# A change to a kernel

A Trainium2 kernel in raw Bass. Each change is traced through the code before it is run; then its result is given, and at the end why.

## The inputs

From the reference program:

~~~python
D_MODEL = 2048
BATCH = 1
SEQ = 256
DEPTH = 2
MIX = D_MODEL
HALF = MIX // 2
HEAD_DIM = 128
N_HEADS = HALF // HEAD_DIM
POOL_WINDOWS = (2, 4, 8, 16)
POOL_GROUPS = len(POOL_WINDOWS)
POOL_GW = HALF // POOL_GROUPS
MOBA_BLOCK = 256
MOBA_TOPK = 3
MOBA_Q_CHUNK = 64
DSA_TOPK_MAX = 256
DSA_IDX_HEADS = 8
DSA_IDX_DIM = 64
DSA_Q_CHUNK = 128
CONV_WIDTH = 31
N_EVEN = (DEPTH + 1) // 2
N_ODD = DEPTH // 2
EVEN_WIDTHS = (HALF, HALF, HALF, HALF, MIX)
EVEN_IN = 4 * HALF + MIX
ODD_WIDTHS = (HALF, HALF, HALF, DSA_IDX_HEADS * DSA_IDX_DIM, DSA_IDX_HEADS, DSA_IDX_DIM, HALF, HALF, MIX)
ODD_IN = 5 * HALF + DSA_IDX_HEADS * DSA_IDX_DIM + DSA_IDX_HEADS + DSA_IDX_DIM + MIX
EPS = 1e-6
NEG_INF = -1e30
kernel_name = 'hybrid_pool_moba_dsa_conformer_trunk'
_drawn_inputs = setup_inputs
def setup_inputs(seed: int = 0) -> dict:
    key = jax.random.key(seed)
    ks = jax.random.split(key, 18)
    f32 = jnp.float32
    def nrm(k, shape, s):
        return jax.random.normal(k, shape, f32) * s
    return {
        'x': nrm(ks[0], (BATCH, SEQ, D_MODEL), 1.0),
        'c': nrm(ks[1], (BATCH, D_MODEL), 1.0),
        'norm_g': 1.0 + nrm(ks[2], (DEPTH, D_MODEL), 0.02),
        'ada_w': nrm(ks[3], (DEPTH, D_MODEL, 3 * D_MODEL), 0.5 * D_MODEL ** -0.5),
        'ada_b': nrm(ks[4], (DEPTH, 3 * D_MODEL), 0.02),
        'w_out': nrm(ks[5], (DEPTH, MIX, D_MODEL), MIX ** -0.5),
        'ev_w_in': nrm(ks[6], (N_EVEN, D_MODEL, EVEN_IN), D_MODEL ** -0.5),
        'pool_w': nrm(ks[7], (N_EVEN, POOL_GROUPS, POOL_GW, POOL_GW), POOL_GW ** -0.5),
        'pool_scale': 1.0 + nrm(ks[8], (N_EVEN, HALF), 0.1),
        'moba_qn': 1.0 + nrm(ks[9], (N_EVEN, HEAD_DIM), 0.02),
        'moba_kn': 1.0 + nrm(ks[10], (N_EVEN, HEAD_DIM), 0.02),
        'od_w_in': nrm(ks[11], (N_ODD, D_MODEL, ODD_IN), D_MODEL ** -0.5),
        'dsa_qn': 1.0 + nrm(ks[12], (N_ODD, HEAD_DIM), 0.02),
        'dsa_kn': 1.0 + nrm(ks[13], (N_ODD, HEAD_DIM), 0.02),
        'conv_w': nrm(ks[14], (N_ODD, CONV_WIDTH, HALF), CONV_WIDTH ** -0.5),
        'conv_b': nrm(ks[15], (N_ODD, HALF), 0.02),
        'conv_ln_g': 1.0 + nrm(ks[16], (N_ODD, HALF), 0.02),
        'conv_ln_b': nrm(ks[17], (N_ODD, HALF), 0.02),
    }
def setup_inputs(seed=0):
    import zlib
    import numpy as np
    out = dict(_drawn_inputs(seed))
    spreads = {}
    factors = {'norm_g': 5.089,
     'ada_b': 2.986,
     'pool_scale': 3.602,
     'moba_qn': 8.0,
     'moba_kn': 8.0,
     'dsa_qn': 8.0,
     'dsa_kn': 8.0,
     'conv_b': 8.0,
     'conv_ln_g': 8.0,
     'conv_ln_b': 8.0}
    for name, (base, spread) in spreads.items():
        noise = np.random.default_rng([zlib.crc32(name.encode()), seed]).standard_normal(out[name].shape)
        drawn = base * np.exp(spread * noise) if base else spread * noise
        out[name] = __import__('jax').numpy.asarray(drawn.astype(out[name].dtype))
    for name, factor in factors.items():
        out[name] = (out[name] * factor).astype(out[name].dtype)
    return out
~~~

## The kernel

This version passes the check below. Parts that the changes do not touch are left out, as marked.

~~~python
from contextlib import ExitStack
import concourse.bass as bass
from concourse import mybir
F32 = mybir.dt.float32
F32R = mybir.dt.float32r
ALU = mybir.AluOpType
ACT = mybir.ActivationFunctionType
AX_X = mybir.AxisListType.X
P = 128
D_MODEL = 2048
SEQ = 256
HALF = D_MODEL // 2
KC = D_MODEL // P
HC = HALF // P
QT = SEQ // P
# ... lines 16 to 20 left out
IDX_DIM = 64
CONV_WIDTH = 31
PAD = CONV_WIDTH - 1
KEYS = P + SEQ
U0, Q0, V0, G0, O0 = 0, 8, 24, 32, 48
AB1, QI1, KW1, Q1, V1, G1, O1 = 64, 80, 84, 85, 101, 109, 125
N_SLABS = 141
AHEAD = 2
PIECE = 1024
UNITS = D_MODEL // P
# ... lines 31 to 41 stand in the diff
C_PSC = C_ADAB + len(PIECES) * HC
C_QK = C_PSC + HC
C_CW = C_QK + 4
C_CB = C_CW + HC * CONV_WIDTH
C_LG = C_CB + HC
C_LB = C_LG + HC
N_PAR = C_LB + HC
def units_at(w):
    first = 4 * UNITS
    for w0, w1, rate in UNIT_RATES:
        if w0 <= w < w1:
            return first + rate * (w - w0), rate
        first += rate * (w1 - w0)
    return None, 0
def conv_plan():
    ops = [(2 * m + s, k) for m in range(HC // 2) for k in range(CONV_WIDTH) for s in range(2)]
    plan, n = {}, 0
    for w0, w1, taps in ((72, 86, 7), (86, 94, 8), (94, 98, 3), (98, 101, 8), (101, 102, 4), (102, 104, 7),
# ... lines 60 to 66 stand in the diff
def build(nc, xT, params, pool_w, w_slabs, ada_units, x1_dram, outT):
    ctx = ExitStack()
    with ctx:
        def sb(name, shape, dt=F32):
            return ctx.enter_context(nc.sbuf_tensor(name, shape, dt))
        def sem(name):
            return ctx.enter_context(nc.semaphore(name))
        raw = sb("raw", [P, 4, 8, P])
        whi = sb("whi", [P, 4, 8, P], F32R)
        wlo = sb("wlo", [P, 4, 8, P], F32R)
        ada = sb("ada", [P, 4, PIECE])
        acc = sb("acc", [P, 2, PIECE])
        hhi = sb("hhi", [P, KC, SEQ], F32R)
        hlo = sb("hlo", [P, KC, SEQ], F32R)
        ghi = sb("ghi", [P, KC, SEQ], F32R)
        glo = sb("glo", [P, KC, SEQ], F32R)
        X = sb("X", [P, KC, SEQ])
        V = sb("V", [P, QT, HALF])
        Y = sb("Y", [P, HC, SEQ])
        U = sb("U", [P, HC, PAD + SEQ])
        T = sb("T", [P, 2, SEQ])
        SG = sb("SG", [P, 2, SEQ])
        SP = sb("SP", [P, 2, KEYS])
        PTs = sb("PTs", [P, 2, KEYS])
        PD = sb("PD", [P, 2, QT, P])
        KD = sb("KD", [P, QT, P])
        D = sb("D", [P, KEYS])
        MK = sb("MK", [P, KEYS])
        DS = sb("DS", [P, 2, KEYS])
        ident = sb("ident", [P, P])
        ones = sb("ones", [P, P])
        QI = sb("QI", [P, IDX_HEADS // 2, SEQ])
        KW = sb("KW", [P, SEQ])
# ... lines 100 to 105 left out
        hgain = sb("hgain", [P, KC])
# ... lines 107 to 114 left out
        qgain = sb("qgain", [P, 2])
        rc = sb("rc", [P, 16])
        psum = [ctx.enter_context(nc.psum_tensor(f"bank{i}", [P, 512], F32)) for i in range(8)]
        Z, S, PT, O, M, XB = psum[0:2], psum[2:4], psum[4], psum[5], psum[6], psum[7]
        VX = V[:].rearrange("p a (b t) -> p (a b) t", t=SEQ)
        PW = V[:].rearrange("p a (b c) -> p (a b) c", c=512).rearrange("p g (k n) -> p g k n", k=2)
# ... lines 121 to 126 left out
        lo_done = sem("lo_done")
        pe_half = sem("pe_half")
        z_free = [sem(f"z_free{i}") for i in range(2)]
        ada_done = sem("ada_done")
        acc_zero = sem("acc_zero")
        mod_sum = sem("mod_sum")
# ... lines 133 to 137 left out
        act_seq = sem("act_seq")
        sq_done = sem("sq_done")
        stat_done = sem("stat_done")
        var_ready = sem("var_ready")
        root_done = sem("root_done")
# ... lines 143 to 148 stand in the diff
        hlo_done = sem("hlo_done")
        qk_stat = sem("qk_stat")
        tanh_done = sem("tanh_done")
        gated = sem("gated")
        ghi_done, glo_done = sem("ghi_done"), sem("glo_done")
# ... lines 154 to 170 left out
        def run(eng, w0, w1, step):
            with eng.Fori(0, (w1 - w0) // 2) as t:
                step(w0, t)
                step(w0 + 1, t)
            if (w1 - w0) % 2:
                step(w1 - 1, None)
        def now(w, t):
            return w if t is None else w + 2 * t
        def half_slot(w, half):
            return (2 * w + half) % 4
        def half_uses(w, half, t):
            n = (2 * w + half) // 4 + 1
            return n if t is None else n + t
        def x_written(eng, layer, count):
            last = (O0, O1)[layer] + count - 1
# ... lines 186 to 192 stand in the diff
            return w // 2 if t is None else w // 2 + t
        @block.sync
        def _(sp):
            sp.sem_inc(lo_done, 4)
            sp.sem_inc(ada_done, 4)
            sp.dma_start(par[:], params).then_inc(par_in, 16)
            sp.dma_start(X[:], xT).then_inc(x_in, 16)
            def load_units(n, count, t):
                for u in range(count):
                    slot = (n + u) % 4
                    unit = n + u if t is None else n + u + 4 * t
                    sp.wait_ge(ada_done, unit + 1)
                    sp.dma_start(ada[:, slot, :], ada_units[bass.ds(unit, 1)].rearrange("a p n -> p (a n)"))\
                      .then_inc(ada_in[slot], 16)
            def load_slab(w, t):
                for half in range(2):
                    slot = half_slot(w, half)
                    sp.wait_ge(lo_done, 2 * now(w, t) + half + 1)
# ... lines 211 to 228 stand in the diff
                    run(sp, w0, w1, step)
        @block.gpsimd
        def _(pool):
            n = [0]
            def own(ins):
                n[0] += 1
                ins.then_inc(pool_self, 1)
                pool.wait_ge(pool_self, n[0])
            pool.memset(acc[:, 0, :], 0.0).then_inc(acc_zero, 1)
            pool.memset(acc[:, 1, :], 0.0).then_inc(acc_zero, 1)
            pool.memset(tab[:], 1.0).then_inc(const, 1)
            pool.memset(ones[:], 1.0).then_inc(const, 1)
            own(pool.memset(ident[:], 0.0))
            pool.affine_select(out=ident[:], in_=ident[:], compare_op=ALU.not_equal, fill=1.0, base=0,
                               pattern=[[-1, P]], channel_multiplier=1).then_inc(const, 1)
            pool.memset(U[:, :, 0:PAD], 0.0).then_inc(const, 1)
# ... lines 245 to 251 left out
            def clear(piece):
                pool.wait_ge(mod_sum, piece - 1)
                pool.memset(acc[:, piece % 2, :], 0.0).then_inc(acc_zero, 1)
# ... lines 255 to 304 left out
            pool.wait_ge(z_free[KW1 % 2], KW1 // 2 + 2)
# ... lines 306 to 319 left out
        def _(act):
            act.sem_inc(pe_half, 4)
            n = [0]
            def own(ins):
                n[0] += 1
                ins.then_inc(act_seq, 1)
                act.wait_ge(act_seq, n[0])
            def hi(w, t, halves=(0, 1)):
                for half in halves:
                    slot = half_slot(w, half)
                    act.wait_ge(raw_in[slot], 16 * half_uses(w, half, t))
                    act.wait_ge(pe_half, 2 * now(w, t) + half + 1)
                    act.activation(whi[:, slot], raw[:, slot], ACT.Copy).then_inc(hi_done, 1)
            def product(w, t):
                act.wait_ge(pe_half, 2 * now(w, t) + 2 + 4)
# ... lines 335 to 337 left out
            def square_x(i, j):
                if i >= 2:
                    act.wait_ge(stat_done, i - 1)
                act.activation(T[:, i % 2, :], X[:, j, :], ACT.Square).then_inc(sq_done, 1)
            def upper_h(layer, chunks):
                for j in chunks:
                    col = HC * H_PIECE[layer][j // GROUP] + GROUP + j % GROUP
                    act.wait_ge(xr_done, KC * layer + j + 1)
                    act.activation(hhi[:, j, :], X[:, j, :], ACT.Identity, bias=mod[:, col:col + 1])\
# ... lines 347 to 352 stand in the diff
                               Z[w % 2][:, 0:SEQ], ACT.Copy, scale=gain)
                act.activation(T[:, w % 2, :], Z[w % 2][:, 0:SEQ], ACT.Square).then_inc(z_free[w % 2], 1)
            def evict_v(w, v0, layer):
                pair = (w - v0) // 2
                if (w - v0) % 2:
                    product(w, None)
                    act.activation(V[:, :, 2 * P * pair:2 * P * (pair + 1)],
                                   Z[(v0 + pair) % 2][:].rearrange("p (a b) -> p a b", a=QT), ACT.Copy)\
                       .then_inc(z_free[(v0 + pair) % 2], 2)
            def tanh_gate(w, t, g0, layer):
# ... lines 363 to 366 left out
                act.activation(T[:, w % 2, :], Z[w % 2][:, 0:SEQ], ACT.Tanh, scale=0.5).then_inc(tanh_done, 1)
            def round_gated(w, t, g0, layer):
                c = now(w, t) - g0
                act.wait_ge(gated, KC * layer + c + 1)
                act.activation(ghi[:, bass.ds(c, 1), :].rearrange("p a t -> p (a t)"), SG[:, w % 2, :],
                               ACT.Copy).then_inc(ghi_done, 1)
# ... lines 373 to 376 left out
            def attend(layer, i):
# ... lines 378 to 387 left out
                if 0 <= i - 1 < HC:
# ... lines 389 to 392 left out
                    act.activation(PTs[:, a % 2, :], PT[:, 0:KEYS], ACT.Copy).then_inc(pt_copied, 1)
                if 0 <= i - 2 < HC:
                    a = HC * layer + i - 2
                    act.wait_ge(pv_done, a + 1)
                    act.activation(X[:, i - 2, :], O[:, 0:SEQ], ACT.Copy).then_inc(o_copied, 1)
# ... lines 398 to 404 left out
            def pool_evict(g):
                act.wait_ge(pool_mm, g + 1)
                for o in range(2):
                    j = 2 * g + o
                    act.activation(Y[:, j, :], PT[:, o * SEQ:(o + 1) * SEQ], ACT.Copy,
                                   scale=par[:, C_PSC + j:C_PSC + j + 1]).then_inc(pool_out, 1)
# ... lines 411 to 413 left out
            act.activation(ctmp[:], par[:, C_C:C_C + KC], ACT.Exp, scale=-1.0).then_inc(cexp, 1)
            for l in range(2):
                own(act.activation(qgain[:, l:l + 1], par[:, C_QK + 2 * l:C_QK + 2 * l + 1], ACT.Copy,
                                   scale=float(P) ** -0.5))
            act.activation(lnh[:], par[:, C_LG:C_LG + 2 * HC], ACT.Copy, scale=0.5).then_inc(act_seq, 1)
            n[0] += 1
            act.wait_ge(x_in, 16)
            for j in range(KC):
                square_x(j, j)
# ... lines 423 to 444 stand in the diff
            pool_evict(2)
            run(act, 18, V0, lambda w, t: step_qk(w, t, Q0, "k", 0))
            for w in range(V0, G0 + 5):
                hi(w + AHEAD, None)
                if w < G0:
                    evict_v(w, V0, 0)
                else:
                    tanh_gate(w, None, G0, 0)
                if w == V0:
                    pool_evict(3)
                    root(1, 2 * KC)
                attend(0, w - V0 - 3)
                if w > G0:
# ... lines 458 to 460 left out
            def square_new(j, t):
                w = O0 + j
                act.wait_ge(z_free[w % 2], bank_uses(w, t) + 2)
# ... lines 464 to 488 left out
            hi(70, None)
            upper_h(1, range(14, 16))
            def step_ab(w, t):
                hi(w + AHEAD, t)
                product(w, t)
                pair = (w - AB1) // 2
                if w % 2 == 0:
                    if t is not None or pair > 0:
                        act.wait_ge(u_done, pair if t is None else pair + t)
                    act.activation(T[:, 0, :], Z[0][:, 0:SEQ], ACT.Copy, scale=0.5).then_inc(z_free[0], 1)
                else:
                    act.activation(T[:, 1, :], Z[1][:, 0:SEQ], ACT.Tanh, scale=0.5).then_inc(z_free[1], 1)
# ... lines 501 to 507 stand in the diff
                    act.wait_ge(u_done, pair - 1)
                for out, s, func in ((half_a, 2 * pair, ACT.Copy), (tanh_b, 2 * pair + 1, ACT.Tanh)):
                    read = act.activation(out, wide(s), func, scale=0.5)
                    if pair < 2:
                        read.then_inc(z_free[pair], 2)
                    else:
                        read.then_inc(s_read, 1)
            hi(73, None)
            step_ab(72, None)
            step_ab(73, None)
            run(act, 74, QI1, step_ab)
            def step_qi(w, t):
                hi(w + AHEAD, t)
                product(w, t)
                act.activation(QI[:, bass.ds(now(w, t) - QI1, 1), :].rearrange("p a t -> p (a t)"),
                               Z[w % 2][:, 0:SEQ], ACT.Copy).then_inc(z_free[w % 2], 1)
# ... lines 524 to 526 left out
            act.activation(KW[:], Z[KW1 % 2][:, 0:SEQ], ACT.Copy).then_inc(z_free[KW1 % 2], 1)
            step_qk(85, None, Q1, "q", 1)
            for w in range(86, 94):
# ... lines 530 to 534 left out
                act.activation(SP[:, hh % 2, :], S[hh % 2][:, 0:KEYS], ACT.Relu,
                               scale=float(IDX_DIM) ** -0.5).then_inc(relu, 1)
            run(act, 94, V1, lambda w, t: step_qk(w, t, Q1, "k", 1))
            def normed(chunks):
                for j in chunks:
                    act.wait_ge(ln_mul, j + 1)
                    act.activation(U[:, j, 0:SEQ], Y[:, j, :], ACT.Tanh, bias=lnh[:, HC + j:HC + j + 1],
                                   scale=lnh[:, j:j + 1])
                    act.activation(Y[:, j, :], Y[:, j, :], ACT.Identity,
                                   bias=par[:, C_LB + j:C_LB + j + 1],
                                   scale=par[:, C_LG + j:C_LG + j + 1]).then_inc(ln_act, 1)
            for w in range(V1, 117):
# ... lines 547 to 558 left out
                if w == 111:
                    act.wait_ge(ln_sub, 1)
                    act.activation(U[:, :, 0:SEQ], Y[:], ACT.Square).then_inc(ln_sq, 1)
                if w in (115, 116):
                    normed(range(2 * (w - 115), 2 * (w - 114)))
            for w in (117, 118):
                step_g(w, None, G1, 1)
                normed(range(2 * (w - 115), 2 * (w - 114)))
            run(act, 119, O1, lambda w, t: step_g(w, t, G1, 1))
            round_gated(O1 - 1, None, G1, 1)
            hi(O1 + AHEAD, None)
            run(act, O1 + 1, N_SLABS - AHEAD, lambda w, t: hi(w + AHEAD, t))
        @block.tensor
        def _(pe):
# ... lines 573 to 581 stand in the diff
                for half in range(2):
                    s = half_slot(w, half)
                    pe.wait_ge(lo_done, 2 * now(w, t) + half + 1 + 4)
                    for k in range(8):
                        c = 8 * half + k
                        if gated_last is not None and c >= KC - 2:
                            pe.wait_ge(glo_done, gated_last - KC + c + 1)
                        mm(out, whi[:, s, k, :], ahi[:, c, :], start=(c == 0), stop=False)
                        mm(out, whi[:, s, k, :], alo[:, c, :], start=False, stop=False)
                        last = mm(out, wlo[:, s, k, :], ahi[:, c, :], start=False, stop=(c == KC - 1))
                        if between is not None and c < KC - 1:
# ... lines 593 to 609 stand in the diff
                slab(w, t, ghi, glo)
            def by_token(bank, chunk, first, last):
                for q in range(QT):
                    ins = mm(bank[:, q:q + 1], chunk[:, q * P:(q + 1) * P], ones[:, 0:1],
                             start=(first and q == 0), stop=last, skip_group_check=True)
                return ins
            def x_stat(i, runtime=None):
                pe.wait_ge(sq_done, (i if runtime is None else runtime) + 1)
                by_token(M, T[:, i % 2, :], i % KC == 0, i % KC == KC - 1).then_inc(stat_done, 1)
            def spread_token(i):
                pe.wait_ge(diag_ready, i + 1)
                for q in range(QT):
                    ins = mm(XB[:, q * P:(q + 1) * P], ones[:], KD[:, q, :], start=True, stop=True)
                ins.then_inc(spread, 1)
            def reduce_piece(p):
                pe.wait_ge(ada_done, UNITS * (p + 1) + 4)
# ... lines 626 to 629 left out
                for j in range(HC):
                    ins = mm(O[:, j:j + 1], acc[:, p % 2, j * P:(j + 1) * P], ones[:, 0:1],
                             start=True, stop=True)
                ins.then_inc(mod_sum, 1)
            def qk_stats(w, t, q0):
                pe.wait_ge(z_free[w % 2], bank_uses(w, t) + 2)
                for q in range(QT):
                    ins = mm(M[:, bass.ds(q * KC + now(w, t) - q0, 1)], T[:, w % 2, q * P:(q + 1) * P],
                             ones[:, 0:1], start=True, stop=True)
                ins.then_inc(qk_stat, 1)
            def pool_product(g):
# ... lines 641 to 643 left out
                for o in range(2):
                    for k in range(2):
                        ins = mm(PT[:, o * SEQ:(o + 1) * SEQ], PW[:, g, k, o * P:(o + 1) * P],
                                 Y[:, 2 * g + k, :], start=(k == 0), stop=(k == 1))
                ins.then_inc(pool_mm, 1)
            def slab_v(w, v0):
                pair, second = (w - v0) // 2, (w - v0) % 2
                b = (v0 + pair) % 2
                bank = Z[b]
                if not second:
                    pe.wait_ge(z_free[b], (v0 + 1 - b) // 2 + 1 + 2 * (pair // 2))
                for half in range(2):
                    s = half_slot(w, half)
                    pe.wait_ge(lo_done, 2 * w + half + 1 + 4)
                    for k in range(4):
                        c = 8 * second + 4 * half + k
                        upper, lower = flat(whi[:, s, 2 * k:2 * k + 2, :]), flat(wlo[:, s, 2 * k:2 * k + 2, :])
                        for q in range(QT):
                            out, tokens = bank[:, q * SEQ:(q + 1) * SEQ], slice(q * P, (q + 1) * P)
                            mm(out, hhi[:, c, tokens], upper, start=(c == 0 and q == 0), stop=False,
                               skip_group_check=True)
                            mm(out, hlo[:, c, tokens], upper, start=False, stop=False, skip_group_check=True)
                            last = mm(out, hhi[:, c, tokens], lower, start=False, stop=(c == KC - 1),
                                      skip_group_check=True)
                    last.then_inc(pe_half, 1)
            def attend(layer, v0, w):
                i = w - v0 - 3
                if 0 <= i + 1 < HC:
# ... lines 672 to 675 left out
                    for q in range(QT):
                        ins = mm(M[:, q * P:(q + 1) * P], ones[:], KD[:, q, :], start=True, stop=True)
# ... lines 678 to 688 left out
                if 0 <= i - 1 < HC:
# ... lines 690 to 695 left out
                    for out, keys, q in ((0, 0, 0), (P, P, 1), (2 * P, 2 * P, 1)):
                        ins = mm(PT[:, out:out + P], SP[:, a % 2, keys:keys + P], PD[:, a % 2, q, :],
                                 start=True, stop=True)
                    ins.then_inc(pt_done, 1)
                if 0 <= i - 2 < HC:
# ... lines 701 to 703 left out
                    pe.wait_ge(z_free[b], (v0 + 1 - b) // 2 + 1 + 2 * (h // 4 + 1))
# ... lines 705 to 710 left out
            def logits(hh):
                c, p0 = hh // 2, IDX_DIM * (hh % 2)
                keys = KW if p0 == 0 else KI
                if hh == 0:
                    pe.wait_ge(z_free[KW1 % 2], KW1 // 2 + 2)
                    pe.wait_ge(s_read, 8)
# ... lines 717 to 720 left out
                mm(S[hh % 2][:, 0:P], QI[p0:p0 + IDX_DIM, c, 0:P], keys[p0:p0 + IDX_DIM, 0:P],
                   start=True, stop=True)
                mm(S[hh % 2][:, P:KEYS], QI[p0:p0 + IDX_DIM, c, P:SEQ], keys[p0:p0 + IDX_DIM, :],
                   start=True, stop=True).then_inc(logit, 1)
            pe.wait_ge(const, 3)
            for i in range(KC):
                x_stat(i)
            spread_token(0)
# ... lines 729 to 737 stand in the diff
                def step(w, t):
# ... lines 739 to 758 stand in the diff
                else:
                    slab_h(w, None)
                if w == V0:
                    qk_stats(w - 1, None, Q0)
                    pool_product(3)
                attend(0, V0, w)
            run(pe, 37, 42, slab_h)
            reduce_piece(6)
            run(pe, 42, O0, slab_h)
# ... lines 768 to 778 left out
            run(pe, 52, 56, slab_x)
# ... lines 780 to 782 left out
            run(pe, 58, AB1, slab_x)
            x_stat(2 * KC - 2)
            keep_warm(7)
            x_stat(2 * KC - 1)
            keep_warm(9)
            spread_token(1)
            keep_warm(9)
            pe.wait_ge(s_added, HC)
            for c in range(KC):
# ... lines 792 to 798 stand in the diff
            for q in range(QT):
                ins = nc.tensor.transpose(XB[:, q * P:(q + 1) * P], KW[:, q * P:(q + 1) * P], ident[:])
            ins.then_inc(wt_done, 1)
            for w in range(86, 94):
                slab_stat(Q1)(w, None)
                logits(w - 86)
            run(pe, 94, V1, slab_stat(Q1))
            for w in range(V1, 117):
                if w < G1:
                    slab_v(w, V1)
                elif w == 113:
                    pe.wait_ge(ln_sq, 1)
                    slab(w, None, hhi, hlo, between=lambda c: c < HC and
# ... lines 812 to 818 left out
                if w == 110:
                    pe.wait_ge(conv_seq, N_TAPS)
                    for j in range(HC):
                        ins = mm(XB[:, 0:SEQ], ones[:], Y[:, j, :], start=(j == 0), stop=(j == HC - 1))
                    ins.then_inc(mean_mm, 1)
# ... lines 824 to 834 left out
        def _(dve):
            n = [0]
            def seq(ins):
                n[0] += 1
                ins.then_inc(dve_seq, 1)
            def settle():
                dve.wait_ge(dve_seq, n[0])
            def lo(w, t, halves=(0, 1)):
                for half in halves:
                    s = half_slot(w, half)
                    dve.wait_ge(hi_done, 2 * now(w, t) + half + 1)
                    dve.tensor_tensor(wlo[:, s], raw[:, s], whi[:, s].bitcast(F32), ALU.subtract)\
                        .then_inc(lo_done, 1)
            def add_units(first, count, t):
                for u in range(count):
                    unit = first + u if t is None else first + u + 4 * t
                    slot, p = (first + u) % 4, first // UNITS
                    uses = (first + u) // 4 + 1
                    k = unit - UNITS * p
                    dve.wait_ge(ada_in[slot], 16 * (uses if t is None else uses + t))
                    dve.wait_ge(ada_done, unit + 4)
                    dve.scalar_tensor_tensor(acc[:, p % 2, :], ada[:, slot, :], cact[:, bass.ds(k, 1)],
                                             acc[:, p % 2, :], ALU.mult, ALU.add).then_inc(ada_done, 1)
            def units(w, t):
                first, count = units_at(w)
                if count:
                    if t is None and first % UNITS == 0:
                        dve.wait_ge(acc_zero, first // UNITS + 1)
# ... lines 863 to 872 left out
            def rsqrt(i, cols, src, count):
                a, s, r, y = (st[:, k, 0:cols] for k in (0, 1, 2, 3))
                dve.tensor_scalar(a, src, 1.0 / count, EPS, ALU.mult, ALU.add).then_inc(var_ready, 1)
# ... lines 876 to 884 left out
            def token_diag():
                for q in range(QT):
                    ins = dve.tensor_scalar(KD[:, q, :], ident[:], rr[:, q:q + 1], None, ALU.mult)
                ins.then_inc(diag_ready, 1)
            def norm_x(layer, j):
# ... lines 890 to 896 stand in the diff
                dve.wait_ge(xr_done, KC * layer + j + 1)
                dve.wait_ge(hhi_done, KC * layer + j + 1)
                dve.scalar_tensor_tensor(hlo[:, j, :], X[:, j, :], mod[:, col:col + 1],
                                         hhi[:, j, :].bitcast(F32), ALU.add, ALU.subtract).then_inc(hlo_done, 1)
# ... lines 901 to 906 left out
            def gate(w, t, g0, layer):
                i = KC * layer + now(w, t) - g0
                half, j = (w - g0) // HC, now(w, t) - g0 - HC * ((w - g0) // HC)
# ... lines 910 to 912 left out
                dve.scalar_tensor_tensor(SG[:, w % 2, :], T[:, w % 2, :], 1.0, Z[w % 2][:, 0:SEQ],
                                         ALU.add, ALU.mult).then_inc(z_free[w % 2], 1)
                if src is X and t is None:
                    dve.wait_ge(o_copied, i + 1 - HC * (1 + layer) if layer == 0 else HC + (w - g0) + 1)
                dve.wait_ge(z_free[w % 2], bank_uses(w, t) + 2)
                dve.scalar_tensor_tensor(SG[:, w % 2, :], flat(src[:, bass.ds(j, 1), :]), factor,
                                         SG[:, w % 2, :], ALU.mult, ALU.mult).then_inc(gated, 1)
# ... lines 920 to 925 left out
            def add_x(w, t, o0, layer):
                j = now(w, t) - o0
                second, seg = (w - o0) // HC, (w - o0) % HC
                dve.wait_ge(pe_half, 2 * now(w, t) + 2 + 4)
# ... lines 930 to 932 left out
                dve.scalar_tensor_tensor(flat(X[:, bass.ds(j, 1), :]), Z[w % 2][:, 0:SEQ],
                                         mod[:, bass.ds(gcol + j, 1)], flat(x),
                                         ALU.mult, ALU.add).then_inc(z_free[w % 2], 1)
            def pool_branch(g):
# ... lines 937 to 953 left out
                for c in range(2):
                    ins = dve.tensor_tensor(d[:, c, 0:win], src[:, c, 16:16 + win], u[:, c, 16:16 + win],
# ... lines 956 to 960 left out
            def attend(layer, i):
# ... lines 962 to 967 left out
                if 0 <= i < HC:
# ... lines 969 to 973 left out
                    for q, (c0, c1) in enumerate(((0, P), (P, KEYS))):
                        ins = dve.scalar_tensor_tensor(SP[:, a % 2, c0:c1], S[a % 2][:, c0:c1],
# ... lines 976 to 981 left out
                if 0 <= i < HC:
                    settle()
                    dve.wait_ge(s_added, a0(layer, i) + 1)
                    for q, (c0, c1) in enumerate(((0, P), (P, KEYS))):
                        ins = dve.tensor_reduce(nm[:, i % 2, q:q + 1], SP[:, i % 2, c0:c1], AX_X, ALU.max,
# ... lines 987 to 993 left out
            def divide(layer, i):
                if 0 <= i < HC:
# ... lines 996 to 999 left out
                    for q in range(QT):
                        ins = dve.tensor_scalar(PD[:, i % 2, q, :], ident[:], rl[:, i % 2, q:q + 1], None, ALU.mult)
                    ins.then_inc(pdiag, 1)
            plan = conv_plan()
            taps = [0]
            def conv(w):
                for j, k in plan.get(w, ()):
                    wcol = C_CW + j * CONV_WIDTH + k
                    if k == 0:
                        dve.wait_ge(u_done, max(4, j + 1))
                        ins = dve.tensor_scalar(Y[:, j, :], U[:, j, 0:SEQ], par[:, wcol:wcol + 1],
                                                par[:, C_CB + j:C_CB + j + 1], ALU.mult, ALU.add)
                    else:
                        dve.wait_ge(conv_seq, taps[0] - 1)
                        ins = dve.scalar_tensor_tensor(Y[:, j, :], U[:, j, k:k + SEQ], par[:, wcol:wcol + 1],
                                                       Y[:, j, :], ALU.mult, ALU.add)
                    ins.then_inc(conv_seq, 1)
# ... lines 1017 to 1028 left out
                make_gain(0, g)
                make_h(0, range(GROUP * g, GROUP * (g + 1)))
            for p in range(4):
                dve.wait_ge(acc_zero, p + 1)
                add_units(UNITS * p, 4, None)
# ... lines 1034 to 1069 stand in the diff
                divide(layer, i - 1)
                if w == v0:
                    dve.wait_ge(qk_stat, 2 * HC * (layer + 1))
                    rsqrt(2 * layer + 1, 2 * KC, M[:, 0:2 * KC], P)
                    dve.sem_inc(rr_ready, 1)
                attend(layer, i)
                units(w, None)
                lo(w + AHEAD, None, (1,))
                if w > g0:
                    split_gated(w - 1, None, g0, layer)
# ... lines 1080 to 1086 stand in the diff
                def step(w, t):
                    plain(w, t)
                    split_gated(w - 1, t, g0, layer)
                    gate(w, t, g0, layer)
                return step
            for w in range(37, O0):
                if w == 42:
                    keep_piece(6)
                step_g(G0, 0)(w, None)
            def step_o(o0, layer):
                def step(w, t):
                    last = w + AHEAD >= N_SLABS
# ... lines 1099 to 1132 left out
            dve.wait_ge(spread, 2)
# ... lines 1134 to 1149 left out
            lo(70, None)
# ... lines 1151 to 1153 left out
            def conv_silu(w):
                for j in range(2 * (w - 116), 2 * (w - 115)):
                    dve.wait_ge(ln_act, j + 1)
                    dve.scalar_tensor_tensor(Y[:, j, :], U[:, j, 0:SEQ], 1.0, Y[:, j, :],
                                             ALU.add, ALU.mult).then_inc(ln_out, 1)
            for w in (71, 72):
                lo(w, None)
                units(w - 1, None)
# ... lines 1162 to 1168 stand in the diff
                                         ALU.add, ALU.mult).then_inc(u_done, 1)
            lo(73, None)
            def second_layer_step(w):
                if w < V1:
# ... lines 1173 to 1179 stand in the diff
                        seq(dve.scalar_tensor_tensor(Y[:, j, :], XB[:, 0:SEQ], -1.0 / HALF, Y[:, j, :],
                                                     ALU.mult, ALU.add))
                    settle()
                    dve.sem_inc(ln_sub, 1)
                if w == 114:
                    dve.wait_ge(var_mm, 1)
                    rsqrt(4, QT, XB[:, 0:QT], HALF)
                    token_diag()
                if w == 115:
                    dve.wait_ge(spread, 3)
                    for j in range(HC):
                        dve.tensor_tensor(Y[:, j, :], Y[:, j, :], XB[:, 0:SEQ], ALU.mult).then_inc(ln_mul, 1)
# ... lines 1192 to 1194 left out
                if w < QI1 and w % 2:
                    j = (w - AB1) // 2
                    dve.wait_ge(z_free[1], w // 2 + 2)
                    dve.wait_ge(z_free[0], w // 2 + 2)
# ... lines 1199 to 1240 left out
            for half in range(2):
                w0 = O1 + HC * half
                dve.wait_ge(xr_in[2 * half], 32)
# ... lines 1244 to 1246 left out
                dve.wait_ge(mod_done, GATE[1] + half + 1)
# ... lines 1248 to 1253 left out
                dve.wait_ge(xr_in[2 * half + 1], 32)
                for w in range(w0 + 4, w0 + HC):
                    step_o(O1, 1)(w, None)
def kernel(**inputs):
# ... lines 1258 to 1273 left out
    ab = np.stack([slabs(ga), slabs(gb)], axis=1).reshape(2 * HC, P, KC, P)
    kw = np.concatenate([ki] + [wi] * (IDX_DIM // IDX_HEADS), axis=1)
    w_slabs = np.concatenate([slabs(inputs["ev_w_in"][0]), slabs(inputs["w_out"][0]), ab, slabs(qi), slabs(kw),
                              slabs(q), slabs(k), slabs(v), slabs(g), slabs(inputs["w_out"][1])])
    def by_token(v):
# ... lines 1279 to 1288 stand in the diff
            return a[layer][..., 2 * D_MODEL + PIECE * n:2 * D_MODEL + PIECE * (n + 1)]
        at, width = GROUP * P * n, GROUP * P
        return np.concatenate([a[layer][..., D_MODEL + at:D_MODEL + at + width],
                               a[layer][..., at:at + width]], axis=-1)
    ada_units = np.concatenate([piece(inputs["ada_w"], *which).reshape(UNITS, P, PIECE) for which in PIECES])
    params = np.concatenate(
        [cols(inputs["c"]), cols(inputs["norm_g"])] + [cols(piece(inputs["ada_b"], *which)) for which in PIECES]
        + [cols(inputs["pool_scale"]), cols(inputs["moba_qn"]), cols(inputs["moba_kn"]),
           cols(inputs["dsa_qn"]), cols(inputs["dsa_kn"]),
           inputs["conv_w"][0].reshape(CONV_WIDTH, HC, P).transpose(2, 1, 0).reshape(P, HC * CONV_WIDTH),
# ... lines 1299 to 1315 left out
~~~

## The check

Each version is built for the chip and then run in the instruction-level simulator with its race detector on. The run must end, and the outputs must be finite and agree with the reference within bounds. A version can fail by a data race, a semaphore race, a deadlock, NaN or inf, wrong values, a read of memory that it has not written, or a refusal by the build. The simulator fills memory that was never written with NaN and refuses most reads of bytes that still belong to an earlier tile.

## Change 1, to the kernel above

~~~diff
--- before.py
+++ after.py
@@ -31,11 +31,11 @@
 GROUP = 4
 PIECES = [("h", 0, 0), ("h", 0, 1), ("h", 0, 2), ("h", 0, 3), ("h", 1, 0), ("h", 1, 1), ("gate", 0, 0),
           ("gate", 0, 1), ("h", 1, 2), ("h", 1, 3), ("gate", 1, 0), ("gate", 1, 1)]
-UNIT_RATES = ((8, 32, 2), (32, 48, 1), (48, 62, 2), (62, 70, 1), (70, 72, 2),
+UNIT_RATES = ((10, 34, 2), (34, 46, 1), (46, 62, 2), (62, 70, 1), (70, 72, 2),
               (110, 111, 2), (112, 113, 2), (115, 117, 1), (121, 125, 1), (125, 132, 2))
 H_PIECE = {0: (0, 1, 2, 3), 1: (4, 5, 8, 9)}
 GATE = {0: 6, 1: 10}
-WIDE = 8
+WIDE = (12, 8)
 C_C = 0
 C_NORM = C_C + KC
 C_ADAB = C_NORM + 2 * KC
@@ -60,7 +60,7 @@
                          (104, 106, 4), (106, 110, 6)):
         for w in range(w0, w1):
             plan[w] = ops[n:n + taps]
-            assert all(w > max(AB1 + 2 * j + 1, AB1 + WIDE - 1) for j, _ in plan[w])
+            assert all(w > max(AB1 + 2 * j + 1, AB1 + WIDE[1] - 1) for j, _ in plan[w])
             n += taps
     assert n >= len(ops)
     return plan
@@ -143,6 +143,8 @@
         diag_ready = sem("diag_ready")
         spread = sem("spread")
         rr_ready = sem("rr_ready")
+        r_copied = sem("r_copied")
+        q_read = sem("q_read")
         s_read = sem("s_read")
         xr_done = sem("xr_done")
         hhi_done = sem("hhi_done")
@@ -186,7 +188,7 @@
             for w in (last - 1, last):
                 eng.wait_ge(z_free[w % 2], w // 2 + 2)
         def wide(s):
-            return (Z[0], Z[1], S[0], S[1])[s // 2][:, s % 2 * SEQ:(s % 2 + 1) * SEQ]
+            return (Z[0], Z[1], S[0], S[1], PT, XB)[s // 2][:, s % 2 * SEQ:(s % 2 + 1) * SEQ]
         def flat(ap):
             return ap.rearrange("p a t -> p (a t)")
         def bank_uses(w, t):
@@ -211,18 +213,17 @@
                     sp.dma_start(raw[:, slot], w_slabs[bass.ds(now(w, t), 1), :, 8 * half:8 * half + 8, :]
                                  .rearrange("a p k n -> p (a k) n")).then_inc(raw_in[slot], 16)
             for p in range(4):
-                with sp.Fori(0, 2) as t:
-                    load_units(UNITS * p, 4, t)
-                load_slab(2 * p, None)
-                load_slab(2 * p + 1, None)
-                with sp.Fori(0, 2) as t:
-                    load_units(UNITS * p + 8, 4, t)
+                for part in range(4):
+                    load_units(UNITS * p + 4 * part, 4, None)
+                    if part < 3 and 3 * p - 1 + part >= 0:
+                        load_slab(3 * p - 1 + part, None)
+            load_slab(WIDE[0] - 1, None)
             def step(w, t):
                 load_slab(w + AHEAD, t)
                 load_units(*units_at(w), t)
-            for w0, w1 in ((6, 8), (8, 32), (32, 48), (48, 62), (62, 72), (72, 110), (110, 125), (125, 131),
+            for w0, w1 in ((10, 34), (34, 46), (46, 62), (62, 72), (72, 110), (110, 125), (125, 131),
                            (131, 132), (132, N_SLABS - AHEAD)):
-                if w0 in (32, 62, 110, 131):
+                if w0 in (34, 62, 110, 131):
                     for w in range(w0, w1):
                         step(w, None)
                 else:
@@ -347,6 +348,8 @@
                         .then_inc(hhi_done, 1)
             def step_qk(w, t, q0, kind, layer):
                 hi(w + AHEAD, t)
+                evict_qk(w, t, q0, kind, layer)
+            def evict_qk(w, t, q0, kind, layer):
                 product(w, t)
                 gain = qgain[:, layer:layer + 1] if kind == "q" else 1.0
                 act.activation(X[:, bass.ds(now(w, t) - q0, 1), :].rearrange("p a t -> p (a t)"),
@@ -423,22 +426,30 @@
             hi(0, None)
             hi(1, None)
             root(0, QT)
+            act.wait_ge(spread, 1)
+            act.activation(DS[:, 0, 0:SEQ], XB[:, 0:SEQ], ACT.Copy).then_inc(r_copied, 1)
             for g in range(KC // GROUP):
                 upper_h(0, range(GROUP * g, GROUP * (g + 1)))
-                hi(2 * g + 2, None)
-                if g == 3:
-                    act.wait_ge(pe_half, 2 * WIDE + 4)
-                    for s in range(WIDE):
-                        read = act.activation(U[:, s, PAD:PAD + SEQ], wide(s), ACT.Copy)
-                        if s < 4:
-                            read.then_inc(z_free[s // 2], 2)
-                        else:
-                            read.then_inc(s_read, 1)
-                hi(2 * g + 3, None)
-            step_qk(8, None, Q0, "q", 0)
-            step_qk(9, None, Q0, "q", 0)
+                for w in range(3 * g + 2, 3 * g + 5 if g < 3 else WIDE[0] + 1):
+                    hi(w, None)
+            act.wait_ge(pe_half, 2 * WIDE[0] + 4)
+            for s in range(8):
+                read = act.activation(U[:, s, PAD:PAD + SEQ], wide(s), ACT.Copy)
+                if s < 4:
+                    read.then_inc(z_free[s // 2], 3)
+                else:
+                    read.then_inc(s_read, 1)
+                if s == 1:
+                    hi(13, None)
+            for i in range(4):
+                act.activation(X[:, i, :], wide(8 + i), ACT.Copy, scale=qgain[:, 0:1])
+                act.activation((T, SG)[i // 2][:, i % 2, :], wide(8 + i), ACT.Square).then_inc(q_read, 1)
+            hi(14, None)
+            act.wait_ge(qk_stat, 4)
+            evict_qk(12, None, Q0, "q", 0)
+            step_qk(13, None, Q0, "q", 0)
             pool_evict(0)
-            run(act, 10, 16, lambda w, t: step_qk(w, t, Q0, "q", 0))
+            run(act, 14, 16, lambda w, t: step_qk(w, t, Q0, "q", 0))
             step_qk(16, None, Q0, "k", 0)
             pool_evict(1)
             step_qk(17, None, Q0, "k", 0)
@@ -501,7 +512,7 @@
             warm(ACT.Tanh)
             for w in (71, 72):
                 hi(w, None)
-            act.wait_ge(pe_half, 2 * (AB1 + WIDE) + 4)
+            act.wait_ge(pe_half, 2 * (AB1 + WIDE[1]) + 4)
             for pair in range(4):
                 half_a, tanh_b = (T, SG)[pair % 2][:, 0, :], (T, SG)[pair % 2][:, 1, :]
                 if pair >= 2:
@@ -573,9 +584,9 @@
             for b in range(2):
                 pe.sem_inc(z_free[b], 1)
             mm = nc.tensor.matmul
-            def keep_warm(count):
+            def keep_warm(count, bank=PT):
                 for _ in range(count):
-                    mm(PT[:, 0:P], ones[:], ident[:], start=True, stop=True)
+                    mm(bank[:, 0:P], ones[:], ident[:], start=True, stop=True)
             def slab(w, t, ahi, alo, gated_last=None, between=None):
                 out = Z[w % 2][:, 0:SEQ]
                 pe.wait_ge(z_free[w % 2], bank_uses(w, t) + 1)
@@ -593,17 +604,20 @@
                             between(c)
                     last.then_inc(pe_half, 1)
             def wide_chunk(layer, w0, c):
-                w, half = w0 + c // 2, c % 2
-                slot = half_slot(w, half)
-                pe.wait_ge(lo_done, 2 * w + half + 1 + 4)
                 pe.wait_ge(hlo_done, KC * layer + c + 1)
-                for s in range(WIDE):
-                    mm(wide(s), whi[:, slot, s, :], hhi[:, c, :], start=(c == 0 and s % 2 == 0), stop=False,
+                count = WIDE[layer]
+                for s in range(count):
+                    half, k = (count * c + s) // 8, (count * c + s) % 8
+                    slot = half_slot(w0, half)
+                    if s == 0 or k == 0:
+                        pe.wait_ge(lo_done, 2 * w0 + half + 1 + 4)
+                    mm(wide(s), whi[:, slot, k, :], hhi[:, c, :], start=(c == 0 and s % 2 == 0), stop=False,
                        skip_group_check=True)
-                    mm(wide(s), whi[:, slot, s, :], hlo[:, c, :], start=False, stop=False, skip_group_check=True)
-                    last = mm(wide(s), wlo[:, slot, s, :], hhi[:, c, :], start=False, stop=(c == KC - 1),
+                    mm(wide(s), whi[:, slot, k, :], hlo[:, c, :], start=False, stop=False, skip_group_check=True)
+                    last = mm(wide(s), wlo[:, slot, k, :], hhi[:, c, :], start=False, stop=(c == KC - 1),
                               skip_group_check=True)
-                last.then_inc(pe_half, 1)
+                    if k == 7:
+                        last.then_inc(pe_half, 1)
             def slab_h(w, t):
                 slab(w, t, hhi, hlo)
             def slab_g(w, t):
@@ -729,9 +743,9 @@
             for p in range(4):
                 if p == 3:
                     pe.wait_ge(ada_done, UNITS * p + 13 + 4)
-                    keep_warm(24)
+                    keep_warm(24, M)
                 reduce_piece(p)
-                keep_warm(9 if p == 3 else 0)
+                keep_warm(9 if p == 3 else 0, M)
                 for c in range(GROUP * p, GROUP * (p + 1)):
                     wide_chunk(0, U0, c)
             def slab_stat(q0):
@@ -739,20 +753,27 @@
                     slab_h(w, t)
                     qk_stats(w - 1, t, q0)
                 return step
-            slab_h(8, None)
-            slab_h(9, None)
-            qk_stats(8, None, Q0)
+            slab_h(12, None)
+            for i in range(4):
+                pe.wait_ge(q_read, i + 1)
+                for q in range(QT):
+                    ins = mm(M[:, q * KC + i:q * KC + i + 1], (T, SG)[i // 2][:, i % 2, q * P:(q + 1) * P],
+                             ones[:, 0:1], start=True, stop=True)
+                ins.then_inc(qk_stat, 1)
+            slab_h(13, None)
+            qk_stats(12, None, Q0)
             pe.wait_ge(pw_in, 16)
             pool_product(0)
-            run(pe, 10, 16, slab_stat(Q0))
+            run(pe, 14, 16, slab_stat(Q0))
             slab_stat(Q0)(16, None)
             pool_product(1)
             slab_stat(Q0)(17, None)
             pool_product(2)
+            run(pe, 18, 20, slab_stat(Q0))
             reduce_piece(4)
-            run(pe, 18, V0, slab_stat(Q0))
+            run(pe, 20, V0, slab_stat(Q0))
             for w in range(V0, G0 + 5):
-                if w == V0 + 2:
+                if w == V0 + 4:
                     reduce_piece(5)
                 if w < G0:
                     slab_v(w, V0)
@@ -792,7 +813,7 @@
                 if c == 2 * GROUP:
                     reduce_piece(9)
                 wide_chunk(1, AB1, c)
-            run(pe, AB1 + WIDE, KW1, slab_h)
+            run(pe, AB1 + WIDE[1], KW1, slab_h)
             slab_h(KW1, None)
             slab_h(85, None)
             pe.wait_ge(z_free[KW1 % 2], KW1 // 2 + 2)
@@ -890,7 +911,8 @@
                 dve.wait_ge(gain_ready, 4 * layer + j // GROUP + 1)
                 if layer and j % 4 == 0:
                     dve.wait_ge(store[j // 4], 16)
-                dve.scalar_tensor_tensor(X[:, j, :], X[:, j, :], hgain[:, j:j + 1], XB[:, 0:SEQ],
+                factors = (DS[:, 0, 0:SEQ], XB[:, 0:SEQ])[layer]
+                dve.scalar_tensor_tensor(X[:, j, :], X[:, j, :], hgain[:, j:j + 1], factors,
                                          ALU.mult, ALU.mult).then_inc(xr_done, 1)
             def lower_h(layer, j):
                 col = HC * H_PIECE[layer][j // GROUP] + GROUP + j % GROUP
@@ -1034,36 +1056,42 @@
                 if p:
                     group_of_h(p - 1)
                 add_units(UNITS * p + 4, 4, None)
-                lo(2 * p, None)
+                if p:
+                    lo(3 * p - 1, None)
                 add_units(UNITS * p + 8, 4, None)
-                lo(2 * p + 1, None)
-                add_units(UNITS * p + 12, 4, None)
+                lo(3 * p, None)
+                add_units(UNITS * p + 12, 2, None)
+                lo(3 * p + 1, None)
+                add_units(UNITS * p + 14, 2, None)
                 if p == 0:
                     dve.wait_ge(stat_done, KC)
                     rsqrt(0, QT, M[:, 0:QT], D_MODEL)
                     token_diag()
-                    dve.wait_ge(spread, 1)
+                    dve.wait_ge(r_copied, 1)
             group_of_h(3)
-            lo(8, None)
-            lo(9, None)
+            lo(WIDE[0] - 1, None)
             def plain(w, t):
                 lo(w + AHEAD, t, (0,))
                 units(w, t)
                 lo(w + AHEAD, t, (1,))
-            plain(8, None)
-            dve.wait_ge(z_free[0], WIDE // 2 + 1)
+            plain(10, None)
+            plain(11, None)
+            plain(12, None)
+            dve.wait_ge(z_free[0], WIDE[0] // 2 + 1)
             pool_branch(0)
-            plain(9, None)
-            dve.wait_ge(z_free[1], WIDE // 2 + 1)
+            plain(13, None)
+            dve.wait_ge(z_free[1], WIDE[0] // 2 + 1)
             pool_branch(1)
-            run(dve, 10, 16, plain)
+            run(dve, 14, 16, plain)
             plain(16, None)
             dve.wait_ge(s_read, 4)
             pool_branch(2)
             plain(17, None)
             pool_branch(3)
+            dve.wait_ge(acc_zero, 6)
+            run(dve, 18, 20, plain)
             keep_piece(4)
-            run(dve, 18, V0, plain)
+            run(dve, 20, V0, plain)
             def attention_step(w, v0, g0, layer, more=None):
                 i = w - v0 - 3
                 lo(w + AHEAD, None, (0,))
@@ -1080,7 +1108,7 @@
                 if w >= g0:
                     gate(w, None, g0, layer)
             for w in range(V0, G0 + 5):
-                if w == V0 + 2:
+                if w == V0 + 4:
                     keep_piece(5)
                 attention_step(w, V0, G0, 0)
             def step_g(g0, layer):
@@ -1162,7 +1190,7 @@
             for pair in range(4):
                 half_a, tanh_b = (T, SG)[pair % 2][:, 0, :], (T, SG)[pair % 2][:, 1, :]
                 if pair < 2:
-                    dve.wait_ge(z_free[pair], (AB1 + WIDE) // 2 + 1)
+                    dve.wait_ge(z_free[pair], (AB1 + WIDE[1]) // 2 + 1)
                 else:
                     dve.wait_ge(s_read, 4 + 2 * (pair - 1))
                 dve.scalar_tensor_tensor(U[:, pair, PAD:PAD + SEQ], tanh_b, 1.0, half_a,
@@ -1173,7 +1201,7 @@
                     plain(w, None)
                 else:
                     attention_step(w, V1, G1, 1)
-            for w in range(AB1 + WIDE, 117):
+            for w in range(AB1 + WIDE[1], 117):
                 if w == 111:
                     dve.wait_ge(mean_mm, 1)
                     for j in range(HC):
@@ -1279,10 +1307,9 @@
         return v.reshape(HC // 2, 2, P, KC, P).transpose(0, 2, 3, 1, 4).reshape(HC // 2, P, 2, KC, P)\
             .transpose(0, 2, 1, 3, 4).reshape(HC, P, KC, P)
     def wide(first):
-        return first.transpose(2, 1, 0, 3).reshape(WIDE, 2, P, WIDE, P).transpose(0, 2, 1, 3, 4)\
-            .reshape(WIDE, P, KC, P)
-    w_slabs = np.concatenate([wide(w_slabs[:WIDE]), w_slabs[WIDE:V0], by_token(w_slabs[V0:G0]), w_slabs[G0:AB1],
-                              wide(w_slabs[AB1:AB1 + WIDE]), w_slabs[AB1 + WIDE:V1], by_token(w_slabs[V1:G1]),
+        return first.transpose(2, 0, 1, 3).reshape(len(first), KC, P, P).transpose(0, 2, 1, 3)
+    w_slabs = np.concatenate([wide(w_slabs[:WIDE[0]]), w_slabs[WIDE[0]:V0], by_token(w_slabs[V0:G0]), w_slabs[G0:AB1],
+                              wide(w_slabs[AB1:AB1 + WIDE[1]]), w_slabs[AB1 + WIDE[1]:V1], by_token(w_slabs[V1:G1]),
                               w_slabs[G1:]])
     def piece(a, kind, layer, n):
         if kind == "gate":
~~~

### Trace

1. Hunks in order.
- Tables: `UNIT_RATES` shifts the ada unit schedule; `WIDE` becomes `(12, 8)`; the `conv_plan` assert takes `WIDE[1]`.
- Two new semaphores, `r_copied` and `q_read`; `wide(s)` gains banks PT and XB.
- Sync: new load order for units and slabs 0..11, and new step ranges.
- Scalar: `evict_qk` split out; XB copied to `DS[:, 0]`; 12 wide chunks evicted, four of them to X with squares in T and SG.
- Tensor: `keep_warm` takes a bank (M for layer 0); `wide_chunk` generalised; four `qk_stat` products; `reduce_piece(4)` and `(5)` moved.
- Vector: `norm_x` reads DS for layer 0; the `lo`, units, pool-branch and `keep_piece` order changes.
- Host: `wide` repacks for any count.

2. Host layout against `wide_chunk`. `first` is [slab, p, kc, n]. After `transpose(2, 0, 1, 3)` the flat row is kc*12+slab, and it is cut into 12 slabs of 16 entries. The kernel uses `half = (12c+s)//8`, `k = (12c+s)%8`. For c=1, s=4: flat 16, half 2, k=0, which is slab 1, half 0, entry 0. For c=15, s=11: flat 191, half 23, k=7. So there are 24 halves and 24 increments of `pe_half`. With count 8, flat is 8c+s, so half=c and k=s, the old packing. This closes.

3. PSUM starts. `start=(c == 0 and s % 2 == 0)` clears a whole bank, and the odd s then overwrites where bits are clear, as the Trainium skill's PSUM page states for the zero region. Each of the six banks holds two 256-column groups, 2 KiB. Closed.

4. Is XB still being read when s=10 of chunk 0 writes it? Spread 0 puts the factors there. Scalar waits `spread` 1, copies to DS and increments `r_copied`; Vector waits `r_copied` 1 at the end of p=0; `group_of_h(0)` runs in p=1 and raises `hlo_done`; Tensor waits `hlo_done` 1 before chunk 0. The same wait covers DS being written before `norm_x` reads it. Closed.

5. Does `keep_warm(24, M)` destroy statistics? `rsqrt(0, ...)` reads M before `token_diag`, and Tensor has already passed `diag_ready` 1 in `spread_token(0)`. The first qk column in M comes after p=3. Closed. PT is no longer touched by `keep_warm` while it accumulates.

6. Weight ring, Scalar side. Group g uses halves 6g..6g+5. `upper_h` of group g+1 follows `hi` of slabs 3g+2..3g+4. The last half, 6g+9, waits `pe_half` 6g+10, meaning 6g+6 halves consumed after the initial 4: exactly group g, without group g+1. For g=3, `hi(11)` needs 20 halves and `hi(12)` needs 22; slabs 9 and 10 supply those. No cycle here.

7. Weight ring, Vector and Sync side. Vector: p=0 does `lo(0)`, `lo(1)`; p=1 does group 0, then `lo(2)`, `lo(3)`, `lo(4)`; p=3 does 8, 9, 10; then group 3 and `lo(11)`. Group 0 on Tensor needs slabs 0..2, so `lo(4)` waits only for work that `lo(2)` enables. Sync for p=1: units 16-19, slab 2, units 20-23, slab 3, units 24-27, slab 4, units 28-31. Slab 4 waits `lo_done` 9 and 10, i.e. halves 4 and 5, `lo(2)`. Units 24-27 wait for units up to 23, consumed before `lo(2)`. Units 32-35 need 30 and 31, after `lo(4)`, whose slab was already issued. `load_slab(11)` needs `lo(9)`. The two-unit calls at 16p+12 and 16p+14 keep slot and use counts right. Closed.

8. Wide eviction. `pe_half` 2*12+4 = 28 = 4+24. Each Z bank gets 3+3 on top of 1, so `z_free` is 7; slab 12 waits 12//2+1 = 7 on bank 0 and slab 13 waits 7 on bank 1. Vector's waits `WIDE[0] // 2 + 1` are also 7. A first increment gives only 4, so no wait is met early. `s_read` still totals 4 in layer 0, so layer 1's `4 + 2 * (pair - 1)` and 8 hold.

9. The four Q chunks. X[0..3] are overwritten: could `lower_h` or `upper_h` still read them? `pe_half` 28 follows every `hlo_done`, which follows every such read. Squares land in T[0], T[1], SG[0], SG[1], and `q_read` counts 1..4. Tensor waits i+1 and writes M columns 0..3 and 16..19. `evict_qk(12)` overwrites T[0] only after `qk_stat` 4. `evict_qk(13)` follows slab 13, which follows those reads in Tensor order. From 14 on, slab w follows `qk_stats(w-2)`. The total is 4+12 = 16 = 2*HC, as Vector waits.
PT and XB reads end before Tensor passes `q_read` 4, so `pool_product(0)` may write PT.

10. Cycle between Scalar and Tensor near slab 12? `hi(13)` needs 24 halves, done. `hi(14)` waits `pe_half` 29 and 30: slab 12, which needs `z_free[0]` 7 (s=0,1 done) and `lo(12)` from `plain(10)`, whose `hi(12)` was issued earlier. Tensor then meets `q_read`, Scalar's `qk_stat` 4 follows, and slab 13 has `z_free[1]` 7 and `lo(13)` from `plain(11)`. `plain(12)` does `lo(14)` and `plain(13)` does `lo(15)`; Sync's slab 15 waits only on `lo(13)`. Closed.

11. Ada units. 48+12+32 = 92, the old 48+16+28, so w=62 still starts at 156. Piece 4 is w 10..17, piece 5 w 18..25, piece 6 w 26..33, piece 7 w 34..47. Vector loops (14,16), (18,20), (20,24) each stay inside one piece; w=18 runs with t set, and the added `dve.wait_ge(acc_zero, 6)` stands in for the skipped wait. Loops on Sync have rate 2 and step 4 per pair; 34..45 at rate 1 is unrolled.

12. Moved reductions. `reduce_piece(4)` before w=20 needs `ada_done` 84, units through 79, finished at `plain(17)`; Tensor reaches it after slabs 18 and 19, whose `lo` come at 16 and 17. `keep_piece(4)` sits at the same w on Vector. Piece 6 starts at w=26 and its clear needs `mod_sum` 5: available. `reduce_piece(5)` at 28 needs 100, units through 95, done at w=25.
Is bank O wanted by attention? PV starts at i-2=0, w=29. Its PTs come from transposes at w=28 that use PD from `divide(layer, i - 1)`, after `keep_piece(5)` on Vector. The exact waits inside `attend` on Tensor are left out; the visible indices pair step w with step w, and nothing printed makes Tensor's step 27 need Vector's step 28.

13. `pool_branch` scratch: the lines naming its buffers are left out. If SG were its scratch, Scalar's new squares there would matter; nothing printed says so, and the 16+win offset indexing of `src` does not fit a 256-wide buffer holding a whole padded chunk.

14. Operands. DS is fp32 SBUF read by Vector; copies from PT and XB run on Scalar, which may read PSUM. Every printed `WIDE` use is indexed. There is no SBUF growth, only two semaphores.

15. Weighing: no fault follows from the printed lines. The riskiest access is the wide accumulation into XB over the factors, closed by `dve.wait_ge(r_copied, 1)` ahead of `hlo_done`. The remaining doubt is in the left-out attention and pool-branch lines. The forecast is a pass.

Verdict before the run: it passes the check (chance of passing: 86 in 100).

### Result

The version passed the check.

## Why change 1 passed

A near version failed with a data race:

~~~text
RaceCondition: Single-core race (core 0)
READ(acc) without proper synchronization with prior op WRITE(acc) which is Pool instruction #21, but this READ is only synchronized with Pool instructions through #20.
Prior Instruction I-845 :  PL Memset wait:S[mod_sum]>=4 out=[dt.float32@acc_set+1024:[[2048, 128], [1, 1024]]] mode=Const constant=0  update:S[acc_zero]++1
[cut]
~~~

From that version to this one:

~~~diff
--- before.py
+++ after.py
@@ -1089,4 +1089,5 @@
             plain(17, None)
             pool_branch(3)
+            dve.wait_ge(acc_zero, 6)
             run(dve, 18, 20, plain)
             keep_piece(4)
~~~

The fragile place is the start of ada piece 5. In `UNIT_RATES` the first entry is now `(10, 34, 2)`, so unit 64 + 2*8 = 80, the first of piece 5, falls on w=18. Vector runs w=18 and 19 through `run(dve, 18, 20, plain)`, where `t` is set. The guard in `units` is `if t is None and first % UNITS == 0`, so its `acc_zero` wait is skipped there.

The line that keeps it right is `dve.wait_ge(acc_zero, 6)`: two initial memsets plus `clear` for pieces 2 to 5 make 6.

The near version differs by that line alone. Its message names a Pool Memset with `wait:S[mod_sum]>=4`, output `acc_set+1024` and update `acc_zero`. That matches `clear(5)`: `piece - 1` is 4 and 5 % 2 selects `acc[:, 1, :]`. The message does not name the reader; likely it is the `scalar_tensor_tensor` in `add_units` at w=18.

In the kernel before the change, unit 80 fell on w=16, where `plain(16, None)` took the guarded wait. Pieces 4 and 6 now start at w=10 and w=26, also with `t` None.

The deciding rule, from the code and the message: Vector must wait for the Pool clear before accumulating into that half of `acc`. The near version on a chip: not run.

The trace in hindsight. Step 11 decided it: it saw that w=18 runs with `t` set and that the wait on `acc_zero` 6 replaces the skipped one. Step 15 named the XB overwrite as riskiest; the near run shows the `acc` clear was the place that broke.

One false step: 11, "Loops on Sync have rate 2". The looped ranges (72, 110) and (132, `N_SLABS - AHEAD`) carry rate 0; the looped ranges that load units do have rate 2.

Step 12 rested in part on the left-out waits in `attend`, and step 13 on left-out `pool_branch` lines and a guess about widths. The pass settles both doubts for the simulator.

To carry over. When a change to a schedule table moves the first use of a recycled buffer, check whether that step now runs inside a hardware loop where the wait is skipped because its guard requires `t is None`.
